# A change to a kernel

A Trainium2 kernel in Tile. Each change is traced through the code before it is run; then its result is given, and at the end why.

## The inputs

From the reference program:

~~~python
D_MODEL = 1024
BATCH = 1
SEQ = 512
DEPTH = 1
SSM_GROUP = 16
SSM_WIDTH = D_MODEL // 2
SSM_GROUPS = SSM_WIDTH // SSM_GROUP
SSM_STATE = 64
CONV_WIDTH = D_MODEL
CONV_K = 3
D_FF = 4 * D_MODEL
NORM_EPS = 1e-6
DT_MIN = 1e-3
DT_MAX = 1e-1
SPLIT_SIZES = (SSM_WIDTH, CONV_WIDTH, CONV_WIDTH, CONV_WIDTH, D_MODEL, D_MODEL)
IN_COLS = sum(SPLIT_SIZES)
SPLIT_POINTS = tuple(int(v) for v in np.cumsum(SPLIT_SIZES)[:-1])
CTX_LEN = 256
GRID_W = 64
MIX_W = D_MODEL
F_W = MIX_W // 2
F_GROUPS = 4
F_GROUP_W = F_W // F_GROUPS
DN_W = MIX_W - F_W
DN_HEADS = 4
DK = DN_W // DN_HEADS
DV = DN_W // DN_HEADS
QK_W = DN_HEADS * DK
V_W = DN_HEADS * DV
CONV_CH = 2 * QK_W + V_W
W_IN = F_W + CONV_CH + V_W + 4 * DN_HEADS
CHUNK = 64
N_GROUPS = 4
EXPERTS_PER_GROUP = 8
N_EXPERTS = N_GROUPS * EXPERTS_PER_GROUP
TOP_K = 2
D_EXPERT = D_MODEL // 2
MOE_BLOCK = 128
EPS = 1e-6
_drawn_inputs = setup_inputs
def setup_inputs(seed=0):
    out = dict(first_inputs(seed))
    for name, value in second_inputs(seed + 1).items():
        if name != "x":
            out[name + "_2"] = value
    return out
def setup_inputs(seed=0):
    import zlib
    import numpy as np
    out = dict(_drawn_inputs(seed))
    spreads = {}
    factors = {'lam_re': 64.0,
     'lam_im': 30.208,
     'log_dt': 28.752,
     'ssm_b_re': 39.779,
     'ssm_b_im': 31.544,
     'ssm_c_re': 38.712,
     'ssm_c_im': 40.552,
     'conv_b': 4.546,
     'norm_mlp_g': 2.725,
     'ctx_2': 5.347,
     'c_ctx_2': 8.0,
     'b_mod_2': 4.131,
     'norm1_g_2': 7.313,
     'onorm_g_2': 8.0,
     'norm2_g_2': 4.418,
     'b_group_2': 8.0,
     'b_router_2': 25.938,
     'final_g_2': 8.456}
    for name, (base, spread) in spreads.items():
        noise = np.random.default_rng([zlib.crc32(name.encode()), seed]).standard_normal(out[name].shape)
        drawn = base * np.exp(spread * noise) if base else spread * noise
        out[name] = __import__('jax').numpy.asarray(drawn.astype(out[name].dtype))
    for name, factor in factors.items():
        out[name] = (out[name] * factor).astype(out[name].dtype)
    return out
~~~

## The kernel

This version passes the check below. Parts that the changes do not touch are left out, as marked.

~~~python
import math
import numpy as np
from contextlib import ExitStack
from functools import partial
import concourse.bass as bass
from concourse import mybir
F32 = mybir.dt.float32
F32R = mybir.dt.float32r
BF16 = mybir.dt.bfloat16
I32 = mybir.dt.int32
AF = mybir.ActivationFunctionType
ALU = mybir.AluOpType
PSUM = bass.MemoryType.PSUM
P = 128
D = 1024
T = 512
KD = D // P
MAGIC = 1.5 * 2.0 ** 23
FILL = 1
NW = 15
NA = 5
# ... lines 22 to 27 left out
def consts_np():
    f32 = np.float32
    p = np.arange(P)
    q = p % 64
    j64 = np.arange(64)
    j32 = np.arange(32)
    parts = {}
    parts["ident"] = np.eye(P)
    same = (p[:, None] // 64) == (p[None, :] // 64)
    parts["triF"] = same & (p[:, None] <= p[None, :])
    parts["triB"] = same & (p[:, None] >= p[None, :])
    parts["same"] = same
    parts["triS"] = p[:, None] < p[None, :]
    parts["mS0"] = j64[None, :] < q[:, None]
    parts["mS1"] = j64[None, :] > q[:, None]
    parts["mI0"] = j64[None, :] >= q[:, None]
    parts["mI1"] = j64[None, :] <= q[:, None]
    odd = (p // 32) % 2
    parts["qm"] = np.stack([odd - 1.0, -1.0 * odd, 1.0 - odd, odd], 1)
    parts["pm"] = np.stack([(p // 16) % 2 == 0, (p // 16) % 2 == 1], 1)
# ... lines 48 to 53 stand in the diff
        cols += v.shape[1]
    out["c_pack"] = np.concatenate([v.astype(f32) for v in parts.values()], 1)
    def cs(num, den):
        a = 2 * np.pi * ((num % den).astype(np.float64)) / den
        return np.cos(a).astype(f32), np.sin(a).astype(f32)
    c, s = cs(p[:, None] * p[None, :], P)
    out["c_dft1"] = np.concatenate([c, s], 1)
    t = np.arange(256)
    d2 = np.zeros((P, 2, 2, 2, 256), f32)
    for par in range(2):
        c, s = cs(t[:, None] * (2 * t[None, :] + par), T)
        for tau in range(2):
            d2[:, tau, par, 0] = c[tau * P:(tau + 1) * P]
            d2[:, tau, par, 1] = -s[tau * P:(tau + 1) * P]
    out["c_dft2"] = d2.reshape(P, 2048)
    return out, off
CONSTS, COFF = consts_np()
class Kern:
    def __init__(self, tc, es, ins):
        self.tc, self.nc, self.es, self.ins = tc, tc.nc, es, ins
# ... lines 74 to 79 stand in the diff
    def pool(self, name, bufs=1, space=None, es=None, **kw):
        es = es or self.es
        if space is None:
            return es.enter_context(self.tc.tile_pool(name=name, bufs=bufs, **kw))
        return es.enter_context(self.tc.tile_pool(name=name, bufs=bufs, space=space, **kw))
# ... lines 85 to 115 left out
    def dense(self, w, aH, aL, consume, c0, ncols, r0=0, kt=8, fill=0, begun=()):
        m = 0
        for c in range(c0, c0 + ncols, 256):
            for H, L, *b in begun[m:] or self.weights(w, r0, kt, c, 256):
                ps = b[0] if b else self.pp.tile([P, T], F32, tag="acc", bufs=3, name=self.nm("acc"))
# ... lines 121 to 124 left out
    def split(self, src, H, L):
        self.nc.scalar.copy(H, src)
        self.nc.vector.tensor_sub(L, src, f(H))
    def rsqrt(self, out, v, w, q, scale, eps):
        V = self.nc.vector
        V.tensor_scalar(w, v, scale * 64 / 9, eps * 64 / 9, op0=ALU.mult, op1=ALU.add)
        V.tensor_scalar(out.bitcast(I32), w.bitcast(I32), -0.5, 1597463007.0, op0=ALU.mult, op1=ALU.add)
# ... lines 132 to 134 left out
        V.scalar_tensor_tensor(out, q, 5.0, out, op0=ALU.add, op1=ALU.mult)
        V.tensor_mul(q, out, out)
        V.scalar_tensor_tensor(q, q, -4.5 / 64, w, op0=ALU.mult, op1=ALU.mult)
        V.scalar_tensor_tensor(out, q, 1.5, out, op0=ALU.add, op1=ALU.mult)
# ... lines 139 to 142 left out
    def spread(self, ps, r, nt):
        nc = self.nc
        pt = self.pp.tile([P, T], F32, tag="tp", bufs=1, name=self.nm("tp"))
        nc.tensor.transpose(pt[:nt, :P], r, self.ident)
        rt = self.cp.tile([4, P], F32, tag="rt", bufs=2, name=self.nm("rt"))
        nc.vector.tensor_copy(rt[:nt], pt[:nt, :P])
        for t in range(nt):
            nc.tensor.matmul(ps[:, t * P:(t + 1) * P], self.ident[:nt, t:t + 1].broadcast_to([nt, P]), rt[:nt],
                             start=True, stop=True, skip_group_check=True)
    def small4(self, n=4):
        return [self.cp.tile([P, n], F32, tag=f"sm{n}{i}", bufs=2, name=self.nm("sm")) for i in range(3)]
    def exp_small(self, pool, out, x, shape, tag):
# ... lines 155 to 158 left out
        ki = pool.tile(shape, I32, tag=tag + "i", name=self.nm("ei"))
# ... lines 160 to 195 left out
    def vectors(self):
        nc, ins = self.nc, self.ins
        tes = ExitStack()
        tp = self.pool("setup", es=tes)
# ... lines 200 to 224 left out
        pt = self.pp.tile([P, T], F32, tag="tp", bufs=1, name=self.nm("tp"))
# ... lines 226 to 230 left out
        pt = self.pp.tile([P, T], F32, tag="tp", bufs=1, name=self.nm("tp"))
# ... lines 232 to 240 left out
            pt = self.pp.tile([P, T], F32, tag="acc", bufs=3, name=self.nm("acc"))
# ... lines 242 to 262 left out
    def s5_prep(self, kp, sp):
# ... lines 264 to 268 left out
        ldt, dt, mag, th, k, r, x2, s4, c4, tmp = (t(n) for n in
            ("ldt", "dt", "mag", "th", "kk", "rr", "x2", "s4", "c4", "tmp"))
        for g2 in range(2):
            src = ins["log_dt"][0].rearrange("(j g) -> g j", g=2)[g2:g2 + 1, :]
            nc.sync.dma_start(ldt[64 * g2:64 * g2 + 64, :], src.to_broadcast([64, 16]))
        V = nc.vector
# ... lines 275 to 279 left out
        V.tensor_scalar(k, k, MAGIC, None, op0=ALU.subtract)
# ... lines 281 to 287 left out
        V.tensor_scalar(q, r, 0.25, None, op0=ALU.mult)
# ... lines 289 to 293 left out
        V.scalar_tensor_tensor(s4, s4, 1.0, q, op0=ALU.add, op1=ALU.mult)
# ... lines 295 to 299 left out
        V.tensor_scalar(c4, c4, 1.0, None, op0=ALU.add)
# ... lines 301 to 330 left out
        V.tensor_tensor(fa, abB, f(ph).unsqueeze(2).broadcast_to(FS), op=ALU.mult)
        V.tensor_scalar(fb, fa, MAGIC, MAGIC, op0=ALU.add, op1=ALU.subtract)
        V.tensor_sub(fa, fa, fb)
        V.tensor_tensor(fb, abB, pl.unsqueeze(2).broadcast_to(FS), op=ALU.mult)
# ... lines 335 to 371 left out
    def s5(self, sp, u, zH, zL):
        nc = self.nc
        V, G = nc.vector, nc.gpsimd
        S = [P, T]
        def t(tag, bufs=1):
            return sp.tile(S, F32, tag=tag, bufs=bufs, name=self.nm(tag))
        st = {}
        for j in range(16):
# ... lines 380 to 405 left out
            zr, zi = m2, m4
# ... lines 407 to 433 left out
    def block1(self):
        nc, ins = self.nc, self.ins
        V, A = nc.vector, nc.scalar
        B = [P, KD, T]
# ... lines 438 to 463 left out
        cH = ap_.tile(B, F32R, tag="D", name="cH")
# ... lines 465 to 493 left out
        yb = a2.tile(B, F32, tag="F", name="yb")
        def take_yb(m, ps):
            A.copy(yb[:, m], ps)
        self.dense(ins["w_conv_out"][0], cH, cL, take_yb, 0, D, fill=1)
        def take_gc(m, ps):
            s = cv.tile([P, T], F32, tag="cg", bufs=3, name=self.nm("sg"))
            A.activation(s, ps, AF.Sigmoid, bias=b_in[:, 36 + m:37 + m])
            V.tensor_mul(yb[:, m], yb[:, m], s)
        self.dense(w_in, xH, xL, take_gc, 4608, D)
# ... lines 503 to 505 left out
        lp = tp = self.pool("late", es=aes)
        ya = lp.tile(B, F32, tag="G", name="ya")
        st = {}
        def take_gb(m, ps):
            s = tp.tile([P, T], F32, tag="sg", bufs=2, name=self.nm("sg"))
            A.activation(s, ps, AF.Sigmoid)
            st[m] = s
        self.fillers.append(self.mod((0, 1)))
# ... lines 514 to 518 left out
        mH = ap_.tile(B, F32R, tag="D", name="mH")
        mL = ap_.tile(B, F32R, tag="E", name="mL")
        def take_gs(m, ps):
            s = tp.tile([P, T], F32, tag="sg", bufs=2, name=self.nm("sg"))
            A.activation(s, ps, AF.Sigmoid, bias=b_in[:, 28 + m:29 + m])
            V.tensor_mul(s, s, ya[:, m])
            V.tensor_add(s, s, yb[:, m])
            self.split(s, mH[:, m], mL[:, m])
        self.dense(w_in, xH, xL, take_gs, 3584, D, fill=1)
# ... lines 528 to 531 left out
        self.hT = hT = hp.tile(B, F32, tag="hT", name="hT")
        self.sqa = hp.tile([P, T], F32, tag="sq", bufs=3, name="sqa")
        self.sqb = hp.tile([P, T], F32, tag="sq", bufs=3, name="sqb")
        self.to_cols(self.load_rows(ins["x"][0], "Z", a2), lambda k, pt: A.copy(hT[:, k], pt))
# ... lines 536 to 539 left out
        def take_h(m, ps):
            V.tensor_add(hT[:, m], ps, hT[:, m])
            A.activation(gH[:, m], hT[:, m], AF.Copy, scale=g[:, m:m + 1])
            V.scalar_tensor_tensor(gL[:, m], hT[:, m], g[:, m:m + 1], f(gH[:, m]), op0=ALU.mult, op1=ALU.subtract)
            if m == 0:
                A.activation(sq, hT[:, m], AF.Square)
            else:
                s = tp.tile([P, T], F32, tag="sg", bufs=2, name=self.nm("sg"))
                A.activation(s, hT[:, m], AF.Square)
                V.tensor_add(sq, sq, s)
        self.dense(ins["w_out"][0], mH, mL, take_h, 0, D)
# ... lines 551 to 556 stand in the diff
        gF = self.v["norm_final_g"]
        for gi in range(4):
            fH = ap_.tile(B, F32R, tag="D", name=self.nm("fH"))
            fL = ap_.tile(B, F32R, tag="E", name=self.nm("fL"))
            def take_f(m, ps):
                r = tp.tile([P, T], F32, tag="sg", bufs=2, name=self.nm("sg"))
# ... lines 563 to 565 left out
            self.dense(ins["w_ff1"][0], gH, gL, take_f, gi * D, D, fill=FILL)
            if gi == 0:
                ps = self.pp.tile([P, T], F32, tag="acc", bufs=3, name=self.nm("acc"))
                nc.tensor.matmul(ps, self.ones, sq, start=True, stop=True)
                w = tp.tile([P, T], F32, tag="sg", bufs=2, name=self.nm("sg"))
                V.tensor_scalar(w, ps, 1.0 / D, 1e-6, op0=ALU.mult, op1=ALU.add)
                V.reciprocal(v2, w)
            def take_o(m, ps):
                s = tp.tile([P, T], F32, tag="sg", bufs=2, name=self.nm("sg"))
                V.tensor_mul(s, ps, v2)
                V.tensor_add(hT[:, m], hT[:, m], s)
                if gi == 3:
                    for dst, sc in ((self.sqa, 1.0), (self.sqb, gF[:, m:m + 1])):
                        if m == 0:
                            A.activation(dst, hT[:, m], AF.Square, scale=sc)
                        else:
                            s = tp.tile([P, T], F32, tag="sg", bufs=2, name=self.nm("sg"))
                            A.activation(s, hT[:, m], AF.Square, scale=sc)
                            V.tensor_add(dst, dst, s)
            self.dense(ins["w_ff2"][0], fH, fL, take_o, 0, D, r0=gi * D, fill=FILL)
# ... lines 586 to 588 left out
    def bview(self, a, shape):
        return a.broadcast_to(shape)
    def setup2(self, tp):
        nc, ins = self.nc, self.ins
        cp = self.cp
        vr = tp.tile([P, P], F32, name="vr2")
# ... lines 595 to 605 left out
        gw = tp.tile([P, 8, 16], F32, name="gw")
# ... lines 607 to 612 left out
        al = tp.tile([P, 8], F32, name="al")
        nc.sync.dma_start(self.dtb, ins["dt_bias_2"].rearrange("l a h -> l (a h)").to_broadcast([P, 8]))
        nc.sync.dma_start(al, ins["a_log_2"].rearrange("l a h -> l (a h)").to_broadcast([P, 8]))
        self.exp_small(tp, self.ea, al, [P, 8], "ea")
# ... lines 617 to 621 left out
    def mod(self, ns):
        nc, ins = self.nc, self.ins
        with ExitStack() as es:
# ... lines 625 to 629 left out
            pt = self.pp.tile([P, T], F32, tag="tp", bufs=1, name=self.nm("tp"))
# ... lines 631 to 656 left out
                pt = self.pp.tile([P, T], F32, tag="tp", bufs=1, name=self.nm("tp"))
# ... lines 658 to 666 left out
        V, A = nc.vector, nc.scalar
# ... lines 668 to 670 left out
            ps = self.pp.tile([P, T], F32, tag="acc", bufs=3, name=self.nm("acc"))
# ... lines 672 to 674 left out
        pt = self.pp.tile([P, T], F32, tag="tp", bufs=1, name=self.nm("tp"))
# ... lines 676 to 678 left out
        def t_(n):
            return dp.tile(S, F32, tag=n, name=self.nm(n))
# ... lines 681 to 687 left out
        V.scalar_tensor_tensor(g, gx, 0.0, e, op0=ALU.max, op1=ALU.add)
        V.tensor_tensor(g, g, self.ea.unsqueeze(1).broadcast_to(S), op=ALU.mult)
        V.tensor_scalar(g, g, -1.0, None, op0=ALU.mult)
        return beta, g
    def delta(self, dp, nt, kT, k_tok, v_tok, beta, g, qT, Sb, fresh, E, oT):
        nc = self.nc
        V, A, M = nc.vector, nc.scalar, nc.tensor
        n = nt * P
        HT = 4 * nt
# ... lines 697 to 699 left out
        def t_(tag, shape, dt=F32, bufs=1):
            return dp.tile(shape, dt, tag=tag, bufs=bufs, name=self.nm(tag))
# ... lines 702 to 715 left out
        V.tensor_tensor(egl, gl_ps, gc, op=ALU.subtract)
# ... lines 717 to 720 left out
        pt = self.pp.tile([P, T], F32, tag="tp", bufs=1, name=self.nm("tp"))
# ... lines 722 to 760 left out
        def pairs(aT, bT, out, mask, scale):
# ... lines 762 to 773 left out
            for d in range(2):
                o = out[:, d]
                if scale is not None:
                    o4 = o.rearrange("p (h t) j -> p h t j", t=nt)
                    s4 = scale[:, :, 4 * d:4 * d + 4].rearrange("p t h -> p h t").unsqueeze(3)
# ... lines 779 to 784 left out
        NI = 2 * HT
# ... lines 786 to 813 left out
        D = {0: x1[:, :HT], 1: x2[:, HT:NI]}
# ... lines 815 to 822 left out
        for step in range(2):
            res = [q_("cp") for _ in range(nb2)]
            for i in range(NI):
                d, a = divmod(i, HT)
                for par in range(2):
                    src = slice(64 * par + 32 * (1 - d), 64 * par + 32 * (1 - d) + 32)
# ... lines 829 to 851 left out
        for d in range(2):
            u4 = U[:, d].rearrange("p (h t) j -> p h t j", t=nt)
            def sc(a):
# ... lines 855 to 890 left out
        for r in range(nch):
            fc = {0: r, 1: nch - 1 - r}
            es = esr[:, r]
            vn = self.pp.tile([P, T], F32, tag="tp", bufs=1, name=self.nm("vn"))
# ... lines 895 to 931 left out
            if qT is not None:
                po = q_("o")
                at = [divmod(fc[d], 2) for d in range(2)]
# ... lines 935 to 957 left out
        ps = self.pp.tile([P, T], F32, tag="tp", bufs=1, name=self.nm("tp"))
# ... lines 959 to 966 left out
        pt = self.pp.tile([P, T], F32, tag="tp", bufs=1, name=self.nm("tp"))
# ... lines 968 to 970 left out
    def tok(self, src, dst, nt, h):
        nc = self.nc
        pt = self.pp.tile([P, T], F32, tag="tp", bufs=1, name=self.nm("tp"))
# ... lines 974 to 978 left out
        V, A = nc.vector, nc.scalar
# ... lines 980 to 1003 left out
            pt = self.pp.tile([P, T], F32, tag="tp", bufs=1, name=self.nm("tp"))
# ... lines 1005 to 1020 left out
            ps = self.pp.tile([P, T], F32, tag="acc", bufs=3, name=self.nm("acc"))
# ... lines 1022 to 1046 left out
    def x_path(self):
        nc, ins = self.nc, self.ins
        V, A, M, Q = nc.vector, nc.scalar, nc.tensor, nc.gpsimd
        B = [P, KD, T]
        nt = 4
        hT, hp = self.hT, self.hp
# ... lines 1053 to 1062 left out
            return self.pp.tile([P, T], F32, tag="acc", bufs=3, name=self.nm("acc"))
# ... lines 1064 to 1077 left out
        r1, e_ = (self.cp.tile([P, 4], F32, name=n) for n in ("r1", "s1"))
# ... lines 1079 to 1081 left out
        first = [(*hl, acc_()) for hl in self.weights(w, 0, 8, 1024, 256)]
# ... lines 1083 to 1135 left out
            pt = self.pp.tile([P, T], F32, tag="tp", bufs=1, name=self.nm("tp"))
# ... lines 1137 to 1148 left out
        E = hp.tile([P, 8, T], F32, tag="hT", name="E")
        late, Sb = {}, [self.S0]
        def oT_():
            late["o"] = dp.tile([P, 4, T], F32, tag="qT", name="oT")
            Sb.append(dp.tile([P, 8, P], F32, tag="pad0", name="S1"))
# ... lines 1154 to 1232 left out
        on = self.v["onorm_g_2"]
# ... lines 1234 to 1260 left out
        self.acc = rp.tile([P, 4, D], F32, name="x3")
        self.ew = [self.pool("ewa", reuse_waits="tile")]
# ... lines 1263 to 1266 left out
        ps = self.pp.tile([P, T], F32, tag="tp", bufs=1, name=self.nm("tp"))
# ... lines 1268 to 1270 left out
        V.tensor_tensor(self.wr, self.wr, G2.unsqueeze(2).broadcast_to([P, 8, 36]), op=ALU.mult)
# ... lines 1272 to 1289 left out
        self.dense(ins["w_out_2"][0], mO, mOl, take_2, 0, D, r0=512, kt=4)
# ... lines 1291 to 1293 left out
        self.rsqrt(r, ps[:, :4], w_, q_, 1.0 / D, 1e-6)
        self.rows = [rp.tile([P, D], F32, tag=f"rows{t}", name=f"rows{t}") for t in range(4)]
        self.wes.close()
        self.route(lt_ps, r)
    def route(self, lt_ps, r2):
        nc, ins = self.nc, self.ins
        V, A, M = nc.vector, nc.scalar, nc.tensor
        rp = self.rp
        self.xmd = self.dr.tile([T + 1, D], F32, name="xmd")
        es = ExitStack()
        self.ew.append(self.pool("ewb", reuse_waits="tile"))
        self.lp = lp = self.pool("lists")
        self.rank = lp.tile([P, 4, 32], F32, name="rank")
        self.vals = vals = lp.tile([P, 4, 16, 6], F32R, name="vals")
        self.toks = lp.tile([P, 4, 2], F32R, name="toks")
        self.extra = lp.tile([1, 33], I32, name="extra")
        self.both = lp.tile([1, 16], I32, name="both")
# ... lines 1311 to 1317 left out
        lg_ps = self.pp.tile([P, T], F32, tag="tp", bufs=1, name="lg")
        for t in range(4):
            M.transpose(lg_ps[:, 36 * t:36 * t + 36], lt[:, t * P:(t + 1) * P], self.ident[:36, :36])
        for t in range(4):
            A.activation(self.rows[t], self.acc[:, t], AF.Copy, scale=r2[:, t:t + 1])
            nc.scalar.dma_start(self.xmd[t * P:(t + 1) * P, :], self.rows[t])
        zr = xp.tile([1, D], F32, name="zr")
        nc.gpsimd.memset(zr, 0.0)
        nc.scalar.dma_start(self.xmd[T:T + 1, :], zr)
        cnt = [0]
        def t_(*shape, dt=F32):
            cnt[0] += 1
            return xp.tile([P, *shape], dt, name=f"rt{cnt[0]}")
        L = t_(4, 36)
        V.tensor_tensor(L, lg_ps[:, :144].rearrange("p (t c) -> p t c", c=36),
                        r2.unsqueeze(2).broadcast_to([P, 4, 36]), op=ALU.mult)
        V.tensor_tensor(L, L, self.br.unsqueeze(1).broadcast_to([P, 4, 36]), op=ALU.add)
        X = mybir.AxisListType.X
        iota = self.c["iota"]
        def bc(a, n):
            return a.unsqueeze(2).broadcast_to([P, 4, n])
        def first_max(a, n):
            m, q, pm, oh = t_(4), t_(4, n), t_(4), t_(4, n)
            V.tensor_reduce(m, a, axis=X, op=ALU.max)
            V.tensor_tensor(q, a, bc(m, n), op=ALU.is_equal)
            V.scalar_tensor_tensor(q, q, -100.0, iota[:, :n].unsqueeze(1).broadcast_to([P, 4, n]),
                                   op0=ALU.mult, op1=ALU.add)
            V.tensor_reduce(pm, q, axis=X, op=ALU.min)
            V.tensor_tensor(oh, q, bc(pm, n), op=ALU.is_equal)
            return m, oh
        def softmax(a, m, n):
            e, s = t_(4, n), t_(4)
            V.tensor_tensor(e, a, bc(m, n), op=ALU.subtract)
            A.activation(e, e, AF.Exp)
            V.tensor_reduce(s, e, axis=X, op=ALU.add)
            V.reciprocal(s, s)
            V.tensor_tensor(e, e, bc(s, n), op=ALU.mult)
            return e
        def pick(e, oh, n):
            q, s = t_(4, n), t_(4)
            V.tensor_mul(q, e, oh)
            V.tensor_reduce(s, q, axis=X, op=ALU.add)
# ... lines 1360 to 1364 left out
        ogB = og.unsqueeze(3).broadcast_to(S4)
        V.tensor_tensor(el, L[:, :, 4:].rearrange("p t (g e) -> p t g e", g=4), ogB, op=ALU.mult)
        V.tensor_reduce(elg, el.rearrange("p t g e -> p t e g"), axis=X, op=ALU.add)
# ... lines 1368 to 1370 left out
        _, o2 = first_max(e2, 8)
        oh12, mk = t_(4, 8), t_(4, 32, dt=BF16)
        def spread(a, b):
            V.tensor_tensor(a.rearrange("p t (g e) -> p t g e", g=4), ogB, b.unsqueeze(2).broadcast_to(S4), op=ALU.mult)
# ... lines 1375 to 1381 stand in the diff
            M.matmul(rk[:, 32 * (4 - n):128], one, mk[:, :n], start=False, stop=(n == 1), skip_group_check=True)
        for t in range(4):
            M.matmul(rk[0:1, 128:160], one[:, 0:1], mk[:, t], start=(t == 0), stop=(t == 3), skip_group_check=True)
        V.scalar_tensor_tensor(self.rank, rk[:, :128].rearrange("p (t e) -> p t e", e=32), 1.0, mk,
# ... lines 1386 to 1389 left out
        V.tensor_scalar(ov, ov, MAGIC, MAGIC, op0=ALU.add, op1=ALU.subtract)
        V.tensor_scalar(ov, ov, 0.0, None, op0=ALU.max)
        V.tensor_copy(self.extra[:, :32], ov)
        V.tensor_reduce(q, ov, axis=X, op=ALU.max)
# ... lines 1394 to 1398 left out
        p1, p2 = pick(pe, o1, 8), pick(pe, o2, 8)
# ... lines 1400 to 1406 left out
        V.tensor_tensor(w12, o1, bc(p1, 8), op=ALU.mult)
        V.tensor_tensor(e2, o2, bc(p2, 8), op=ALU.mult)
        V.tensor_add(w12, w12, e2)
# ... lines 1410 to 1415 stand in the diff
                V.tensor_copy(hi, w4[:, :, a, c])
                V.tensor_sub(v4[:, :, a, :, 3 + 2 * c], w4[:, :, a, c], f(hi))
        es.close()
    def moe(self, out):
        nc, ins, tc = self.nc, self.ins, self.tc
        V, A, M = nc.vector, nc.scalar, nc.tensor
# ... lines 1422 to 1424 left out
        acc = self.acc
        wg, wu, wd = (ins[f"w_{n}_2"][0] for n in ("gate", "up", "down"))
        iota = self.c["iota"]
        r1 = self.rp.tile([P, 4, 512], F32, tag="h3a", name="moe1")
# ... lines 1429 to 1448 stand in the diff
                                  w[e, k0 * P:(k0 + n) * P].rearrange("(k p) c -> p k c", p=P))
                ts.append(tl.rearrange("p (k c) -> p k c", k=n))
            return ts
        def onehot(p):
            oh = t_("oh", [P, 4, P], F32R, 2, self.lp)
            V.tensor_tensor(oh.rearrange("p t (e s) -> p t e s", e=2),
                            iota[:, :64].unsqueeze(1).unsqueeze(1).broadcast_to([P, 4, 2, 64]),
                            ranks(p).unsqueeze(3).broadcast_to([P, 4, 2, 64]),
                            op=ALU.is_equal)
            return oh
        def per_slot(oh, v):
            pw = p_("cb", 3)
            for t in range(4):
                M.matmul(pw[:, :v.shape[-1]], oh[:, t], v[:, t], start=(t == 0), stop=(t == 3))
            return pw
        def gather(out_, idx):
            nc.gpsimd.indirect_dma_start(
                out=out_, out_offset=None, in_=self.xmd,
                in_offset=bass.IndirectOffsetOnAxis(ap=idx, axis=0))
        def index(pw, tag):
            idx = t_("idx" + tag, [P, 1], I32, 2, self.lp)
# ... lines 1470 to 1485 stand in the diff
                for k in range(4):
                    kk = 4 * hf + k
                    M.transpose(ps[:, k * P:(k + 1) * P], xt[:, kk * P:(kk + 1) * P], self.ident)
                for k in range(4):
                    kk = 4 * hf + k
                    A.activation(xs[:, kk], ps[:, k * P:(k + 1) * P], AF.Identity, scale=self.G2[:, kk:kk + 1],
                                 bias=self.sh2[:, kk:kk + 1])
        def gate_up(ws, xs, s0, tag="gu", bufs=1, between=(), start=4):
            gu = p_(tag, bufs)
            between = list(between)
            for k in range(8):
                if k >= start:
                    for fn in between[:3 if k < 6 else 1 if k == 6 else 0]:
                        fn()
                        between.remove(fn)
                for j in range(2):
                    M.matmul(gu[64 * j:64 * j + 64], xs[:, k, s0:s0 + 64], ws[2 * (k // 4) + j][:, k % 4],
                             start=(k == 0), stop=(k == 7), tile_position=(0, 64 * j), skip_group_check=True)
            A.activation(sg, gu[64:], AF.Silu)
            V.tensor_mul(hid, gu[:64], sg)
            for fn in between:
                fn()
        def hidden(first=V.tensor_copy):
            pt = p_("tr", 1)
            for q in range(4):
                M.transpose(pt[:, q * 64:(q + 1) * 64], hid[:, q * P:(q + 1) * P], self.ident[:64, :64])
            hT = t_("hT", [P, 4, 64])
# ... lines 1513 to 1531 stand in the diff
            def part(j, t):
                cs = slice(512 * j, 512 * j + 512)
                ps = p_("cb", 3)
                for n, (oT, yy) in enumerate(es):
                    M.matmul(ps, oT[:, t * P:(t + 1) * P], yy[:, cs], start=(n == 0), stop=(n == len(es) - 1))
                V.tensor_add(acc[:, t, cs], acc[:, t, cs], ps)
            return [partial(part, j, t) for j in range(2) for t in range(4) if es]
        def places(rank, o, n, tag):
            oh = t_("oh" + tag, [P, 4, P], F32R)
            ne = rank.shape[2]
            rk = t_("rk" + tag, [P, 4, ne])
            V.tensor_scalar(rk, rank, -float(o), None, op0=ALU.add)
            S_ = [P, 4, ne, n]
            for r in range(0, P, ne * n):
                V.tensor_tensor(oh[:, :, r:r + ne * n].rearrange("p t (e s) -> p t e s", e=ne),
                                iota[:, :n].unsqueeze(1).unsqueeze(1).broadcast_to(S_),
                                rk.unsqueeze(3).broadcast_to(S_), op=ALU.is_equal)
            return oh
        def ranks(p):
            return self.rank[:, :, expert(2 * p):expert(2 * p) + 9:8]
        xb1 = r1[:, 3].rearrange("p (k s) -> p k s", k=8)
# ... lines 1553 to 1557 left out
        def normed(ps, xb):
            S_ = [P, 8, 64]
            V.tensor_tensor(xb, ps.rearrange("p (k s) -> p k s", k=8), self.G2.unsqueeze(2).broadcast_to(S_), op=ALU.mult)
            V.tensor_tensor(xb, xb, self.sh2.unsqueeze(2).broadcast_to(S_), op=ALU.add)
            return xb
        def block_up(ws, xb, h):
            gu = p_("dn", 1)
            for k in range(8):
                for o in range(4):
                    j, c = divmod(o, 2)
                    M.matmul(gu[32 * o:32 * o + 32, :256], xb[:, k, 32 * h:32 * h + 32],
                             ws[2 * (k // 4) + j][:, k % 4, 256 * c:256 * c + 256],
                             start=(k == 0), stop=(k == 7), tile_position=(0, 32 * o), skip_group_check=True)
            sb, hb = (t_(n, [P, 256])[:64] for n in ("sb", "hb"))
# ... lines 1572 to 1578 stand in the diff
            hT = t_("hTb", [P, 4, 32])
            V.tensor_copy(hT.rearrange("p (c h) s -> p h c s", h=2), pt[:, :P].rearrange("p (h c s) -> p h c s", h=2, c=2))
            dn = p_("dn", 1)
            for q in range(4):
# ... lines 1583 to 1590 stand in the diff
                A.copy(yyb[32 * h:32 * h + 32, cs], yb[a])
                V.tensor_sub(yyb[64 + 32 * h:96 + 32 * h, cs], yb[a], f(yH[a]))
        def more(p, pw):
            idx, w = index(pw, "1"), listed(pw, 32, "1")
            at = t_("at", [P, 1], bufs=3)
            V.tensor_scalar(at, pw[:, 0:1], float(T), None, op0=ALU.add)
            nx = nc.values_load(self.both[0:1, p:p + 1], min_val=0, max_val=28,
# ... lines 1598 to 1604 stand in the diff
            V.tensor_copy(idx, w[:64, :, 0])
            return idx, w
        def rows2(far, h):
            gather(xt1[64:], far[0][:, h:h + 1])
        def vals(p):
            return self.vals[:, :, p]
        def wide_up(ws):
            gate_up(ws, normed(prepare(64), t_("xb2", [P, 8, 64])), 0, "cb", 3)
        def wide_down(ws, w):
            for fn in combined([down(ws, hidden(), w[:, 1:2], w[:, 0:1], yx, "b")]):
                fn()
# ... lines 1616 to 1627 stand in the diff
                            ies.enter_context(tc.If(nx > 1 + 2 * b))
                            far = further(per_slot(places(ranks(i // 2), 96 + 64 * b, 64, "b"), vals(i // 2)))
                            rows2(far, i % 2)
# ... lines 1631 to 1637 stand in the diff
        with tc.high_priority():
            ohs = [onehot(p) for p in range(2)]
            pw = per_slot(ohs[0], self.toks)
# ... lines 1641 to 1647 stand in the diff
        for o in range(4):
            nc.scalar.dma_start(m5b[32 * o:32 * o + 32], self.mod5[:, 256 * o:256 * o + 256].to_broadcast([32, 256]))
        yyb, yx = t_("yyb", [P, D], F32R), t_("rows3", [P, D], F32R, pool=self.rp)
        for j in range(2):
            V.tensor_scalar(yyb[:, 512 * j:512 * j + 512], iota, 0.0, None, op0=ALU.mult)
            A.activation(xt1[:, 512 * j:512 * j + 512], iota, AF.Copy, scale=0.0)
        columns()
        oh1, oh2 = places(ranks(0), 64, 32, "b"), places(ranks(0), 96, 64, "2")
        firsts, far = [], None
        def ahead():
            nonlocal far
# ... lines 1659 to 1665 stand in the diff
            if h == 0 and p < 14:
                oh = onehot(p + 2)
            ws = load(i)
            if i:
                with tc.If(length(i, engines=[mybir.EngineType.Pool]) > 1):
                    rows2(far, h)
            if h and p < 15:
# ... lines 1673 to 1686 stand in the diff
            else:
                if p < 15:
                    columns()
                if p < 14:
                    pw = per_slot(oh, vals(p + 2))
            hT = hidden(V.tensor_copy if h else A.copy)
            if p < 15:
                if h == 0:
# ... lines 1695 to 1701 stand in the diff
                wv.append(fetch(pw))
            elif i == 29:
                nc.scalar.dma_start(xt, ins["final_g_2"].rearrange("(a d) -> a d", a=1).to_broadcast([P, D]))
            if pw1:
                firsts.append(more(p + 1, pw1))
            now = far
            if pw2:
# ... lines 1709 to 1719 stand in the diff
            for i in range(32):
                nx = length(i)
                with tc.If(nx > last):
                    ws = load(i)
                    rc = t_("rc", [P, 4, 2])
                    V.tensor_scalar(rc, ranks(i // 2), -32.0 * last, None, op0=ALU.add)
                    with tc.For_i(last, nx, 2):
                        V.tensor_scalar(rc, rc, -64.0, None, op0=ALU.add)
                        far = further(per_slot(places(rc, 0, 64, "b"), vals(i // 2)))
                        rows2(far, i % 2)
                        wide_up(ws)
# ... lines 1731 to 1737 stand in the diff
                cs = slice(512 * j, 512 * j + 512)
                parts[4 * j + t]()
                A.activation(sq[:, cs], acc[:, t, cs], AF.Square, accum_out=s2[:, t, j:j + 1])
            if t % 2:
                ss, r, w, q = (mp.tile([P, 2], F32, name=f"f{n}{t}") for n in "srwq")
                V.tensor_add(ss, s2[:, t - 1:t + 1, 0], s2[:, t - 1:t + 1, 1])
                self.rsqrt(r, ss, w, q, 1.0 / D, 1e-6)
                rr[t - 1], rr[t] = r[:, 0:1], r[:, 1:2]
        for t in range(4):
            a = acc[:, t]
# ... lines 1748 to 1751 left out
                V.scalar_tensor_tensor(a, a, rr[t], fg, op0=ALU.mult, op1=ALU.mult)
            (nc.sync, nc.scalar)[t % 2].dma_start(out[t * P:(t + 1) * P, :], a)
    def run(self, out):
        self.ppes = ExitStack()
# ... lines 1756 to 1761 stand in the diff
        self.ppes.close()
        self.moe(out)
_INS = ["x", "norm_mix_g", "w_in", "b_in", "lam_re", "lam_im", "log_dt", "ssm_b_re", "ssm_b_im", "ssm_c_re",
        "ssm_c_im", "ssm_d", "w_glu_a", "w_glu_b", "conv_w", "conv_b", "w_conv_out", "w_out", "norm_mlp_g", "w_ff1",
# ... lines 1766 to 1768 left out
_OUT = (1, T, D)
# ... lines 1770 to 1772 left out
def kernel(**inputs):
# ... lines 1774 to 1778 left out
    data = {n: np.ascontiguousarray(inputs[n]) for n in _INS}
    data.update(CONSTS)
    for name, a in data.items():
        arrays[f"in_{name}_dram"] = a
        ins[name] = nc.dram_tensor(f"in_{name}_dram", a.shape, mybir.dt.from_np(a.dtype), kind="ExternalInput").ap()
# ... lines 1784 to 1788 left out
~~~

## The check

Each version is built for the chip and then run in the instruction-level simulator with its race detector on. The run must end, and the outputs must be finite and agree with the reference within bounds. A version can fail by a data race, a semaphore race, a deadlock, NaN or inf, wrong values, a read of memory that it has not written, or a refusal by the build. The simulator fills memory that was never written with NaN and refuses most reads of bytes that still belong to an earlier tile. Tile gives a tile its slot at its first write; tiles of one tag take their slots in the order in which the code first writes them, while other ready work may be reordered; a deadlock over slots is found when the kernel is built.

## Change 1, to the kernel above

~~~diff
--- before.py
+++ after.py
@@ -48,6 +48,7 @@
     parts["ab"] = np.tile(np.concatenate([np.arange(32) * 16, np.arange(16)]), (P, 1))
     parts["iota"] = np.tile(np.arange(T), (P, 1))
     parts["tok"] = np.stack([p + P * t - T for t in range(4)], 1)
+    parts["sc"] = np.stack([4 * T + p // 64, 2 * (p % 64), 8 * T + p // 32, 4 * (p % 32)], 1)
     out, off, cols = {}, {}, 0
     for k, v in parts.items():
         off[k] = (cols, v.shape[1])
@@ -74,6 +75,7 @@
         self.n = 0
         self.fillers = []
         self.chunk = 0
+        self.turn = 1
     def nm(self, s):
         self.n += 1
         return f"{s}_{self.n}"
@@ -551,6 +553,10 @@
         aes.close()
         fes = ExitStack()
         tp = self.pool("ff", es=fes)
+        zr = tp.tile([P, D], F32, name="zr")
+        nc.gpsimd.memset(zr, 0.0)
+        for t in range(0, 2 * T, P):
+            nc.scalar.dma_start(self.yd[t:t + P], zr)
         v2 = tp.tile([P, T], F32, name="v2")
         xp = self.pool("ctxk", es=fes)
         self.fillers.append(self.ctx_path(xp))
@@ -1375,7 +1381,7 @@
         V.tensor_add(oh12, o1, o2)
         spread(mk, oh12)
         V.tensor_copy(self.toks, self.c["tok"].unsqueeze(2).broadcast_to([P, 4, 2]))
-        V.tensor_copy(vals[:, :, :, 0:2], self.c["tok"].unsqueeze(2).unsqueeze(3).broadcast_to([P, 4, 16, 2]))
+        V.tensor_copy(vals[:, :, :, 0], self.c["tok"].unsqueeze(2).broadcast_to([P, 4, 16]))
         rk = self.pp.tile([P, T], F32, tag="q", bufs=4, name="rk")
         M.matmul(rk[:, :128], tri, mk, start=True, stop=False, skip_group_check=True)
         for n in (3, 2, 1):
@@ -1410,6 +1416,13 @@
         spread(wt, w12)
         w4 = wt.rearrange("p t (a c b) -> p t a c b", a=2, c=2)
         v4 = vals.rearrange("p t (b a) v -> p t a b v", a=2)
+        s2, tk, d2 = t_(4, 32), t_(4), t_(4, 2, 8)
+        spread(s2, o2)
+        s4 = s2.rearrange("p t (a c b) -> p t a c b", a=2, c=2)
+        V.tensor_scalar(tk, self.c["tok"], -float(T), None, op0=ALU.add)
+        V.tensor_tensor(d2, s4[:, :, :, 0], s4[:, :, :, 1], op=ALU.add)
+        for a in range(2):
+            V.scalar_tensor_tensor(v4[:, :, a, :, 1], d2[:, :, a], float(T), bc(tk, 8), op0=ALU.mult, op1=ALU.add)
         for a in range(2):
             for c in range(2):
                 hi = v4[:, :, a, :, 2 + 2 * c]
@@ -1429,20 +1442,22 @@
         yr = self.rp.tile([P, 2, D], F32R, tag="h3b", name="moey")
         xt, xs, xt1 = (self.rp.tile([P, D], F32, tag=f"rows{t}", name=f"moe2{t}") for t in range(3))
         xs = xs.rearrange("p (k s) -> p k s", k=8)
-        m5, y, sg, hid = r1[:, 0], r1[:, 1], r1[64:, 2], r1[:64, 2]
+        m5, sg, hid = r1[:, 0], r1[64:, 2], r1[:64, 2]
         def t_(tag, shape, dt=F32, bufs=1, pool=mp):
             return pool.tile(shape, dt, tag=tag, bufs=bufs, name=self.nm(tag))
         def p_(tag, bufs):
             return pp.tile([P, 512], F32, tag=tag, bufs=bufs, name=self.nm(tag))
         def expert(i):
             return i % 4 * 8 + i // 4
+        def chunk(name, dt=F32):
+            c = self.chunk % NW
+            self.chunk += 1
+            return self.ew[c >= NA].tile([P, 2048], dt, tag=f"ew{c}", name=self.nm(name))
         def load(i):
             e = expert(i)
             ts = []
             for w, k0, n in ((wu, 0, 4), (wg, 0, 4), (wu, 4, 4), (wg, 4, 4), (wd, 0, 2), (wd, 2, 2)):
-                c = self.chunk % NW
-                self.chunk += 1
-                tl = self.ew[c >= NA].tile([P, 2048], F32, tag=f"ew{c}", name=self.nm("ew"))
+                tl = chunk("ew")
                 if UNGATED < self.chunk <= NW:
                     A.copy(tl[0:1, 0:1], go)
                 nc.sync.dma_start(tl.rearrange("p (k c) -> p k c", k=n),
@@ -1470,16 +1485,30 @@
             V.tensor_scalar(idx, pw[:, 0:1], float(T), None, op0=ALU.add)
             return idx
         def listed(pw, n, tag):
-            w = t_("wv" + tag, [P, 2, 2], F32, 4)
-            V.tensor_scalar(w[:, :, 0], pw[:, 0:1].broadcast_to([P, 2]), float(T), None, op0=ALU.add)
+            w = t_("wv" + tag, [P, 2, 3], F32, 4)
+            V.tensor_scalar(w[:, :, 0:3:2], pw[:, 0:2].unsqueeze(1).broadcast_to([P, 2, 2]), float(T), None, op0=ALU.add)
             V.tensor_reduce(w[:, :, 1], pw[:, 2:6].rearrange("p (e v) -> p e v", e=2), axis=X, op=ALU.add)
             for b in range(0, P, 2 * n):
                 V.tensor_copy(w[b + n:b + 2 * n, 0], w[b:b + n, 0])
                 V.tensor_copy(w[b:b + n, 1], w[b + n:b + 2 * n, 1])
             return w
+        def targets(w, n, tag):
+            m = P // n
+            base, own = (self.c["sc"][:, m - 2 + i:m - 1 + i] for i in range(2))
+            q, a = (t_(x + tag, [P, 2]) for x in ("tq", "ta"))
+            sx = t_("sx" + tag, [P, 2], I32, 4)
+            V.scalar_tensor_tensor(q, w[:, :, 2], float(T), own.broadcast_to([P, 2]), op0=ALU.is_equal, op1=ALU.mult)
+            V.tensor_scalar(a, w[:, :, 2], -float(T), float(m), op0=ALU.add, op1=ALU.mult)
+            V.scalar_tensor_tensor(sx, a, base, q, op0=ALU.add, op1=ALU.add)
+            return sx
+        def scatter(sx, src, m):
+            nc.gpsimd.indirect_dma_start(
+                out=self.yd.rearrange("r (m c) -> (r m) c", m=m),
+                out_offset=bass.IndirectOffsetOnAxis(ap=sx, axis=0), in_=src, in_offset=None)
         def fetch(pw):
             gather(xt, index(pw, ""))
-            return listed(pw, 64, "")
+            w = listed(pw, 64, "")
+            return w, targets(w, 64, "")
         def columns():
             for hf in range(2):
                 ps = p_("xt", 2)
@@ -1513,19 +1542,24 @@
             for q, put in ((0, first), (2, V.tensor_copy)):
                 put(hT[:, q:q + 2], pt[:, 64 * q:64 * q + 128].rearrange("p (k s) -> p k s", k=2))
             return hT
-        def down(ws, hT, wsl, idf, yy, tag=""):
+        def outputs(ws, hT, wsl):
             dn = p_("dn", 1)
             for q in range(4):
                 for j in range(2):
                     M.matmul(dn[64 * j:64 * j + 64], hT[:, q], ws[4 + q // 2][:, q % 2, 512 * j:512 * j + 512],
                              start=(q == 0), stop=(q == 3), tile_position=(0, 64 * j), skip_group_check=True)
+            self.turn = 4 - self.turn
+            y = r1[:, self.turn]
             V.scalar_tensor_tensor(y, dn, wsl, m5, op0=ALU.mult, op1=ALU.mult)
+            return y
+        def down(ws, hT, wsl, idf, yy, tag=""):
+            y = outputs(ws, hT, wsl)
             for j in range(2):
                 cs = slice(512 * j, 512 * j + 512)
                 a, b = slice(64 * j, 64 * j + 64), slice(64 - 64 * j, P - 64 * j)
                 A.copy(yy[a, cs], y[a])
                 V.tensor_sub(yy[b, cs], y[a], f(yy[a, cs]))
-            oT = t_("oh" + tag if tag else "oT", [P, T], F32R, 1 if tag else 2)
+            oT = t_("oh" + tag, [P, T], F32R) if tag else places_of[len(pair)]
             V.tensor_scalar(oT, iota, idf, None, op0=ALU.is_equal)
             return oT, yy
         def combined(es):
@@ -1572,7 +1606,7 @@
             A.activation(sb, gu[64:, :256], AF.Silu)
             V.tensor_mul(hb, gu[:64, :256], sb)
             return hb
-        def block_down(ws, w, hb, h):
+        def block_down(ws, w, hb, h, sx):
             pt = p_("tr", 1)
             for c in range(2):
                 M.transpose(pt[:, c * 64:c * 64 + 64], hb[:, c * P:c * P + P], self.ident[:64, :64])
@@ -1583,8 +1617,12 @@
                 for o in range(4):
                     M.matmul(dn[32 * o:32 * o + 32, :256], hT[:, q], ws[4 + q // 2][:, q % 2, 256 * o:256 * o + 256],
                              start=(q == 0), stop=(q == 3), tile_position=(0, 32 * o), skip_group_check=True)
-            yb, yH = t_("sb", [P, 256]), t_("hb", [P, 256], F32R)
+            yb = t_("sb", [P, 256])
             V.scalar_tensor_tensor(yb, dn[:, :256], w[:, 1:2], m5b, op0=ALU.mult, op1=ALU.mult)
+            if sx is not None:
+                scatter(sx, yb, 4)
+                return
+            yH = t_("hb", [P, 256], F32R)
             A.copy(yH, yb)
             for o in range(4):
                 cs, a = slice(256 * o, 256 * o + 256), slice(32 * o, 32 * o + 32)
@@ -1598,7 +1636,7 @@
                                 engines=[mybir.EngineType.Pool])
             with tc.If(nx > 0):
                 gather(xt1[:64], idx[:64])
-            return w, at
+            return w, at, targets(w, 32, "1") if p < 15 else None
         def further(pw):
             w = listed(pw, 64, "2")
             idx = t_("idx2", [64, 2], I32, 2, self.lp)
@@ -1616,12 +1654,15 @@
         def length(i, **kw):
             e = expert(i)
             return nc.values_load(self.extra[0:1, e:e + 1], min_val=0, max_val=14, **kw)
-        def longer(i, ws, nx, w, xb, far):
+        def longer(i, ws, nx, first, xb, far):
+            w, sx = first[0], first[2]
+            if sx is not None:
+                sx = sx[:, i % 2:i % 2 + 1]
             with tc.If(nx > 0):
                 with tc.If(nx > 1) as more_:
                     hb = block_up(ws, xb, i % 2)
                     wide_up(ws)
-                    block_down(ws, w[:, i % 2], hb, i % 2)
+                    block_down(ws, w[:, i % 2], hb, i % 2, sx)
                     wide_down(ws, far[1][:, i % 2])
                     with ExitStack() as ies:
                         for b in range(1, INLINE):
@@ -1631,7 +1672,7 @@
                             wide_up(ws)
                             wide_down(ws, far[1][:, i % 2])
                 with more_.Else():
-                    block_down(ws, w[:, i % 2], block_up(ws, xb, i % 2), i % 2)
+                    block_down(ws, w[:, i % 2], block_up(ws, xb, i % 2), i % 2, sx)
         engs = [mybir.EngineType.PE, mybir.EngineType.DVE, mybir.EngineType.Activation, mybir.EngineType.Pool]
         mes = ExitStack()
         mes.enter_context(tc.manual_schedule(engines={mybir.EngineType.PE}))
@@ -1641,7 +1682,8 @@
             gather(xt, index(pw, ""))
             go = t_("go", [1, 1])
             A.copy(go, xt[0:1, 0:1])
-        wv = [listed(per_slot(ohs[0], vals(0)), 64, "")]
+        w0 = listed(per_slot(ohs[0], vals(0)), 64, "")
+        wv = [(w0, targets(w0, 64, ""))]
         nc.scalar.dma_start(m5[:64], self.mod5[:, :512].to_broadcast([64, 512]))
         nc.scalar.dma_start(m5[64:], self.mod5[:, 512:].to_broadcast([64, 512]))
         m5b = t_("m5b", [P, 256])
@@ -1659,7 +1701,7 @@
             wv.append(fetch(per_slot(ohs[1], vals(1))))
             firsts.append(more(0, per_slot(oh1, vals(0))))
             far = further(per_slot(oh2, vals(0)))
-        pair, prev = [], []
+        pair, back = [], []
         nx = length(0, engines=engs)
         for i in range(32):
             p, h = divmod(i, 2)
@@ -1673,14 +1715,13 @@
                 oh2 = places(ranks(p + 1), 96, 64, "2")
             if h == 0 and 0 < p < 15:
                 oh1 = places(ranks(p + 1), 64, 32, "b")
-            gate_up(ws, xs, 64 * h, between=combined(pair if i == 31 else prev) if i else [ahead],
+            gate_up(ws, xs, 64 * h, between=combined(pair) if i == 31 else [] if i else [ahead],
                     start=4 if i else 1)
             if i == 0:
                 with tc.If(length(0, engines=[mybir.EngineType.Pool]) > 1):
                     rows2(far, 0)
                 oh1 = places(ranks(1), 64, 32, "b")
             nx0, nx = nx, length(i + 1, engines=engs) if i < 31 else None
-            prev = []
             pw = pw1 = pw2 = None
             if h == 0:
                 ps = prepare(0)
@@ -1695,7 +1736,11 @@
                     pw1 = per_slot(oh1, vals(p + 1))
                 else:
                     pw2 = per_slot(oh2, vals(p + 1))
-            pair.append(down(ws, hT, wv[p][:, h, 1:2], wv[p][:, h, 0:1], yr[:, h]))
+            w, sx = wv[p]
+            if p < 15:
+                scatter(sx[:, h:h + 1], outputs(ws, hT, w[:, h, 1:2]), 2)
+            else:
+                pair.append(down(ws, hT, w[:, h, 1:2], w[:, h, 0:1], yr[:, h]))
             if h == 0:
                 xb = normed(ps, xb1)
             if pw:
@@ -1709,11 +1754,23 @@
                 far = further(pw2)
             if i == 31:
                 most = nc.values_load(self.extra[0:1, 32:33], min_val=0, max_val=14)
-            longer(i, ws, nx0, firsts[p][0], xb, now)
-            if h:
-                ob = t_("ob", [P, T], F32R)
+            longer(i, ws, nx0, firsts[p], xb, now)
+            if i >= 29:
+                for t, tl in back:
+                    for j in range(2):
+                        V.tensor_add(acc[:, t], acc[:, t], tl[:, j])
+                if i == 29:
+                    tl = chunk("oT", F32R)
+                    places_of = [tl[:, 512 * j:512 * j + 512] for j in range(3)]
+                back = []
+                for t in {29: (0, 1), 30: (2, 3), 31: ()}[i]:
+                    tl = chunk("yd").rearrange("p (c d) -> p c d", c=2)
+                    nc.sync.dma_start(tl, self.yd[:2 * T].rearrange("(c t p) d -> t p c d", c=2, p=P)[t])
+                    back.append((t, tl))
+            if i == 31:
+                ob = places_of[2]
                 V.tensor_scalar(ob, iota, firsts[p][1], None, op0=ALU.is_equal)
-                prev, pair = pair + [(ob, yyb)], []
+                pair.append((ob, yyb))
         mes.close()
         last = 1 + 2 * INLINE
         with tc.If(most > last):
@@ -1731,7 +1788,7 @@
                         wide_down(ws, far[1][:, i % 2])
         fg, sq = xt, xs.rearrange("p k s -> p (k s)")
         s2 = mp.tile([P, 4, 2], F32, name="s2")
-        parts = combined(prev[1:])
+        parts = combined(pair[1:])
         rr = [None] * 4
         for t in range(4):
             for j in range(2):
@@ -1756,6 +1813,7 @@
         self.es.enter_context(self.ppes)
         self.dr = self.pool("dram", space=bass.MemoryType.DRAM)
         self.mod5 = self.dr.tile([1, D], F32, name="mod5")
+        self.yd = self.dr.tile([2 * T + 64, D], F32, name="yd")
         self.setup()
         self.block1()
         self.x_path()
~~~

### Trace

1. Hunks in order.
- `parts["sc"]`: four new constant columns.
- `self.turn = 1`: a Python counter.
- block1: `zr` [128,1024] in pool "ff", and eight DMAs of zeros into `self.yd` rows 0..1023.
- route: `vals` column 1 is no longer a copy of column 0. New `s2`, `tk`, `d2` compute it.
- moe: `y` leaves the fixed `r1[:, 1]`. `chunk()` now hands out ring tiles `ew{c}`.
- `listed` has three columns. `targets` and `scatter` are new, and `fetch` returns a pair.
- `outputs` is split from `down`, and `y` is `r1[:, self.turn]`. oT is now `places_of[len(pair)]`.
- `block_down` may scatter `yb`. `more` returns three values, and `longer` passes `sx`.
- Main loop: experts 0..29 scatter, and 30 and 31 append to `pair`. The tails of i = 29, 30, 31 load `yd` through ring chunks and add it to `acc`. `ob` is `places_of[2]`.
- Final `combined(pair[1:])`, and `self.yd` [1088,1024] in DRAM.

2. Is every row of `yd` that is read written first? The zero loop `range(0, 2 * T, P)` gives t = 0,128,..,896, so rows 0..1023. The read is `self.yd[:2 * T]`, also rows 0..1023. Rows 1024..1087 are only scatter targets. `self.yd` is made in `run` before `block1`. Closed by the loop bound.

3. Target arithmetic. `tok` is t-512, so `tk` is t-1024. Column 1 is 512*d2 + t-1024, which is t-1024 for a first choice and t-512 for a second. After `float(T)` is added, `w[:, :, 2]` is t-512, or t, or 512 for an empty slot. Since t is at most 511, no real slot equals 512. For m=2: (w-512)*2 + 2048 + p//64 gives 2t+j, or 2(t+512)+j. Empty gives 2048 + p//64 + 2*(p%64), at most 2175, and the view has 2176 rows. For m=4, empty reaches 4096+3+124 = 4223, below 4352. The real rows are 4t+o or 4(t+512)+o. All indices in one DMA are distinct, which the DMA page of the Trainium skill demands of a scatter.

4. Can a token be in both experts of a pair, which would spoil `d2`? Pair members are e and e+8, in different groups. `spread` multiplies by the group one-hot `ogB`, so at most one is selected. `d2` adds `s4[..., 0]` and `s4[..., 1]`, of shape [P,4,2,8], the shape of `d2`. Good.

5. `listed`: output `w[:, :, 0:3:2]` is [P,2,2] and the input is `pw[:, 0:2]` broadcast to [P,2,2]. The partition copies move `w[.., 0]`, now three wide, so the target reaches the duplicate slots. `sx` has 4 buffers, and at most about three pairs are live. No fault here.

6. `y` in `r1[:, self.turn]`: the first call gives 4-1 = 3, the next 1, then 3. But `xb1 = r1[:, 3]` holds the block input for both h=0 and h=1. Does an h=1 main call land on 3? Calls per trip are one main, one `wide_down`, and INLINE-1 more, so INLINE+1. With INLINE even, odd trips get slot 1 and even trips get slot 3, before `normed` rewrites `xb1`. With INLINE odd, every main call gets 3, and `block_up(ws, xb, 1)` would read a wrong tile. Even with INLINE = 2, the second inline `wide_down` at h=0 writes slot 3 before the h=1 block. INLINE stands in left-out lines, so this remains possible wrong data and no more.

7. The ring. `chunk` uses `c = self.chunk % NW` with NW = 15 and tag `ew{c}`. The pools come from `self.pool(...)` with `bufs=1`, so each tag has one slot. A chunk's slot is taken again 15 calls later. Number the calls from the i=29 tail:
- 0: `tl = chunk("oT", F32R)`
- 1, 2: `yd` for t = 0, 1
- 3..8: `load(30)`, six chunks
- 9, 10: `yd` for t = 2, 3 in the i=30 tail
- 11..16: `load(31)`, six chunks
Call 15 has the same residue as call 0, whatever the starting count. In `load` the order is `(wu,0),(wg,0),(wu,4),(wg,4),(wd,0),(wd,2)`, so 15 = 11+4 is the fifth: `ws[4]`, the first `wd` piece of expert 31.

8. Is the oT chunk finished by then? Its first write is at i=30 in `down`: `len(pair)` is 0, so `places_of[0]`. At i=31 `combined(pair)` reads it. Then `down` at i=31 calls `outputs`, and writes `places_of[1]`. The tail writes `places_of[2]` as `ob`. The reads of entries 1 and 2 come in `parts = combined(pair[1:])`, after the loop. These are all slices of one tile, so its release depends on them all.

9. Follow the wait. The DMA into `ws[4]` of expert 31 needs the slot of oT. That slot is free only after the matmuls of `combined(pair[1:])`. Those take `yy = yr[:, 1]`, copied from `y`, which comes from `dn`, whose matmuls read `ws[4 + q // 2][:, q % 2, ...]`, and for q = 0, 1 that is `ws[4]`. The circle closes: `ws[4]` waits for oT, oT waits for the final combine, the combine waits for `ws[4]`. Could reordering break it? No, the chain after the slot wait is made of data dependencies. Could the order of the tag's tiles be swapped? oT is written in i=30, before `load(31)`, and code order fixes that.

10. Does anything cut the count? The chunk requests in the loop are `load(i)` once per trip, `tl = chunk("oT", F32R)` at i = 29 and the tail sets `{29: (0, 1), 30: (2, 3), 31: ()}`. The printed `ws = load(i)` stands in the loop body ahead of `gate_up`, so `load(31)` follows the tail of i=30. The count of 17 stands against 15 slots.

11. The `yd` chunks 1 and 2 are reused never or at call 16. Call 16 takes the slot of chunk 1, which is added to `acc` in the i=30 tail. That does not hang. Likewise the last weights of expert 29 are released before their slots are wanted.

12. Weighing: the `xb1` overlap depends on INLINE and routing and would show only in a finished run. The slot circle holds for every input and schedule and is met when the kernel is built. The forecast is a deadlock over slot `ew{c}` between oT and the `wd` chunk of expert 31.

Verdict before the run: it deadlocks (chance of passing: 5 in 100).

### Result

The version deadlocked.

~~~text
DeadlockException: Deadlock detected!
Tile ew_3660_23751 (needed by I-23752, InstDMACopy from kernel.py::1463) is waiting for a slot of tag 'ew0' of pool 'ewa' (bufs=1); all of that tag's slots are held by oT_3589_23316.
If the tiles on a line above must be live at the same time, raise bufs= for their tag or give some of them another tag.
  line 1843, in kernel: with tile.TileContext(nc) as tc:
~~~

## Trying a fix

Steps 7 to 9 found this. Thirty loads of six chunks precede `tl = chunk("oT", F32R)`, so it is request 180, residue 0: `oT_3589_23316` in 'ew0' of 'ewa'. `ew_3660_23751` is `load(31)`'s fifth chunk, request 195. The places need slots outside the ring.

~~~diff
--- before.py
+++ after.py
@@ -76,5 +76,4 @@
         self.fillers = []
         self.chunk = 0
-        self.turn = 1
     def nm(self, s):
         self.n += 1
@@ -1543,5 +1542,5 @@
                 put(hT[:, q:q + 2], pt[:, 64 * q:64 * q + 128].rearrange("p (k s) -> p k s", k=2))
             return hT
-        def outputs(ws, hT, wsl):
+        def outputs(ws, hT, wsl, slot=1):
             dn = p_("dn", 1)
             for q in range(4):
@@ -1549,6 +1548,5 @@
                     M.matmul(dn[64 * j:64 * j + 64], hT[:, q], ws[4 + q // 2][:, q % 2, 512 * j:512 * j + 512],
                              start=(q == 0), stop=(q == 3), tile_position=(0, 64 * j), skip_group_check=True)
-            self.turn = 4 - self.turn
-            y = r1[:, self.turn]
+            y = r1[:, slot]
             V.scalar_tensor_tensor(y, dn, wsl, m5, op0=ALU.mult, op1=ALU.mult)
             return y
@@ -1560,5 +1558,5 @@
                 A.copy(yy[a, cs], y[a])
                 V.tensor_sub(yy[b, cs], y[a], f(yy[a, cs]))
-            oT = t_("oh" + tag, [P, T], F32R) if tag else places_of[len(pair)]
+            oT = t_("oh" + tag, [P, T], F32R) if tag else t_("oh", [P, T], F32R, 2, self.lp)
             V.tensor_scalar(oT, iota, idf, None, op0=ALU.is_equal)
             return oT, yy
@@ -1739,5 +1737,5 @@
             w, sx = wv[p]
             if p < 15:
-                scatter(sx[:, h:h + 1], outputs(ws, hT, w[:, h, 1:2]), 2)
+                scatter(sx[:, h:h + 1], outputs(ws, hT, w[:, h, 1:2], 3 - 2 * h), 2)
             else:
                 pair.append(down(ws, hT, w[:, h, 1:2], w[:, h, 0:1], yr[:, h]))
@@ -1760,7 +1758,4 @@
                     for j in range(2):
                         V.tensor_add(acc[:, t], acc[:, t], tl[:, j])
-                if i == 29:
-                    tl = chunk("oT", F32R)
-                    places_of = [tl[:, 512 * j:512 * j + 512] for j in range(3)]
                 back = []
                 for t in {29: (0, 1), 30: (2, 3), 31: ()}[i]:
@@ -1769,5 +1764,5 @@
                     back.append((t, tl))
             if i == 31:
-                ob = places_of[2]
+                ob = t_("oh2", [P, T], F32R)
                 V.tensor_scalar(ob, iota, firsts[p][1], None, op0=ALU.is_equal)
                 pair.append((ob, yyb))
~~~

Tag "oh" is last needed at i = 27 and "oh2" at i = 29, so their three slots stay free for the places, also past the later `load` calls, without new space. Request 15 then follows a `yd` chunk already added. Step 6's overlap is mended too: only the h = 0 main output, made before `normed`, takes `r1[:, 3]`. A race around `yd`, or a space shortage hidden so far, remains the risk; passing is likelier than not. Chance of passing: 77 in 100.

The patched version passed the check.

The build gets past the slot circle and the patched version passes the check; it was not run on a chip. That fits the cause. The try's "Request 15" is counted, as in step 7, from the tail of i = 29; counted from the start it is request 195. The `slot` hunk was not tested alone, and whether the check would have failed without it rests on the routing and on the left-out `INLINE`. It gives up the alternation on every call: the scattered outputs still go to `r1[:, 3]` for h = 0 and `r1[:, 1]` for h = 1, but every `wide_down` output, and those of experts 30 and 31, now take `r1[:, 1]`. The scatters and the `yd` chunks stay. The patch cures the fault.

## Why change 1 failed

The rule, from the message: with bufs=1, the next tile of a tag waits until the last use of the tile that holds the slot. It is fatal when that last use itself needs the waiting tile.

Before the change only weights went round the ring, and each was used up in its own expert's trip. The place matrices had their own tags, `oT` and `ob`, outside the ring, so no load waited for the final combine.

On a chip. The build stops while the instructions are being ordered, so no program exists and nothing reaches a chip.

The trace in hindsight. The forecast of a deadlock was right. Step 7 decided it by finding that "Call 15 has the same residue as call 0", and step 9 followed the dependencies round.

Step 11 is false in "reused never or at call 16": chunk 1 is retaken at call 16, but chunk 2 at call 17, by the first `load(i)` under `tc.If(nx > last)`. That does not alter the finding.

Step 10 stops its count at the loop. The loads after it go round the ring again, still ahead of `parts = combined(pair[1:])`, so a place tile left in the ring would have been asked for its slot there too.

Step 6 left its overlap open because `INLINE` is not printed. Its argument reaches an overwrite of `xb1` for odd `INLINE`, and for even `INLINE` from 2 on when an h = 0 expert is long enough to run the second `wide_down`; the overwrite matters when the h = 1 expert has `nx > 0`. The failing version never ran, and the patched version no longer alternates the slots on every call, so neither run settles whether the check's routing would have shown it.

To carry over. When a long-lived tile is put into a rotating ring of one-slot tags, count the requests to the next use of its tag, and check whether the tile's last use depends, directly or through other instructions, on the load that wants that slot.
